# A change to a kernel

A Trainium2 kernel in Tile for eight cores. Each change is traced through the code before it is run; then its result is given, and at the end why.

## The inputs

From the reference program:

~~~python
D_MODEL = 1024
BATCH = 1
SEQ = 2048
DEPTH = 2
HGRN_HEADS = 4
HGRN_KEY = 128
HGRN_VAL = 128
HGRN_KW = HGRN_HEADS * HGRN_KEY
HGRN_VW = HGRN_HEADS * HGRN_VAL
HGRN_CHUNK = 64
POOL_WINDOWS = (2, 4, 8, 16)
POOL_GROUP = 128
POOL_WIDTH = POOL_GROUP * len(POOL_WINDOWS)
FOX_HEADS = 16
FOX_HEAD_DIM = 64
FOX_WIDTH = FOX_HEADS * FOX_HEAD_DIM
FOX_BLOCK = 128
EVEN_IN = 2 * HGRN_KW + 2 * HGRN_VW + 2 * POOL_WIDTH
EVEN_MIX = HGRN_VW + POOL_WIDTH
ODD_IN = 4 * FOX_WIDTH + FOX_HEADS
N_EVEN = (DEPTH + 1) // 2
N_ODD = DEPTH // 2
EPS = 1e-6
kernel_name = 'hybrid_hgrn2_pool_fox_adaln'
_drawn_inputs = setup_float32
def setup_float32(seed: int = 0) -> dict:
    key = jax.random.key(0)
    ks = jax.random.split(key, 16)
    nrm = jax.random.normal
    f32 = jnp.float32
    return {
        'x': nrm(ks[0], (BATCH, SEQ, D_MODEL), f32),
        'c': nrm(ks[1], (BATCH, D_MODEL), f32),
        'norm_g': 1.0 + 0.05 * nrm(ks[2], (DEPTH, D_MODEL), f32),
        'ada_w': 0.5 * D_MODEL ** -0.5 * nrm(ks[3], (DEPTH, D_MODEL, 3 * D_MODEL), f32),
        'ada_b': 0.02 * nrm(ks[4], (DEPTH, 3 * D_MODEL), f32),
        'hgrn_lb': 0.1 * nrm(ks[5], (DEPTH + 1, HGRN_KW), f32),
        'even_w_in': D_MODEL ** -0.5 * nrm(ks[6], (N_EVEN, D_MODEL, EVEN_IN), f32),
        'hgrn_onorm_g': 1.0 + 0.05 * nrm(ks[7], (N_EVEN, HGRN_VW), f32),
        'pool_w': POOL_GROUP ** -0.5 * nrm(ks[8], (N_EVEN, len(POOL_WINDOWS), POOL_GROUP, POOL_GROUP), f32),
        'pool_scale': 1.0 + 0.05 * nrm(ks[9], (N_EVEN, POOL_WIDTH), f32),
        'even_w_out': EVEN_MIX ** -0.5 * nrm(ks[10], (N_EVEN, EVEN_MIX, D_MODEL), f32),
        'odd_w_in': D_MODEL ** -0.5 * nrm(ks[11], (N_ODD, D_MODEL, ODD_IN), f32),
        'fox_b_f': jax.random.uniform(ks[12], (N_ODD, FOX_HEADS), f32, 1.0, 4.0),
        'fox_qnorm_g': 1.0 + 0.05 * nrm(ks[13], (N_ODD, FOX_HEAD_DIM), f32),
        'fox_knorm_g': 1.0 + 0.05 * nrm(ks[14], (N_ODD, FOX_HEAD_DIM), f32),
        'odd_w_out': FOX_WIDTH ** -0.5 * nrm(ks[15], (N_ODD, FOX_WIDTH, D_MODEL), f32),
    }
def setup_float32(seed=0):
    import zlib
    import numpy as np
    out = dict(_drawn_inputs(seed))
    spreads = {}
    factors = {'norm_g': 2.843,
     'ada_b': 3.086,
     'hgrn_lb': 7.319,
     'hgrn_onorm_g': 7.71,
     'pool_scale': 8.0,
     'fox_qnorm_g': 8.0,
     'fox_knorm_g': 8.0}
    for name, (base, spread) in spreads.items():
        noise = np.random.default_rng([zlib.crc32(name.encode()), seed]).standard_normal(out[name].shape)
        drawn = base * np.exp(spread * noise) if base else spread * noise
        out[name] = __import__('jax').numpy.asarray(drawn.astype(out[name].dtype))
    for name, factor in factors.items():
        out[name] = (out[name] * factor).astype(out[name].dtype)
    return out
def setup_inputs():
    return {k: jnp.asarray(v).astype(jnp.bfloat16) for k, v in setup_float32(0).items()}
~~~

## The kernel

This version passes the check below. Parts that the changes do not touch are left out, as marked.

~~~python
import numpy as np
import ml_dtypes
import concourse.bass as bass
from concourse import mybir
from concourse.kernels.custom_comms.mesh import tile_mesh_allgather_device, tile_mesh_alltoall_device
F32 = mybir.dt.float32
BF = mybir.dt.bfloat16
FP = mybir.dt.float16
U16 = mybir.dt.uint16
AF = mybir.ActivationFunctionType
ALU = mybir.AluOpType
AX = mybir.AxisListType
EPS = 1e-6
ALL = ("core_a", "core_b", "hbm")
GROUPS = [list(range(8))]
LEVELS = (64, 32, 16)
NIMG = 6
def input_shard_spec():
    return {"ada_w": (None, None, ALL), "ada_b": (None, ALL)}
def _consts():
    p = np.arange(128)[:, None]
    f = np.arange(128)[None, :]
# ... lines 23 to 36 left out
    tab = np.zeros((8, 128, 80), np.float32)
# ... lines 38 to 49 left out
def kernel(tc, ins, outs):
# ... lines 51 to 55 left out
    tab_d = nc.inline_tensor(tab_np, name="tab")
    def seq(after, before, why):
        tc.add_manual_dep(after.ins, before.ins.name,
                          mybir.DependencyInfo(mybir.DependencyClass.NoSync, mybir.DependencyReason.DATA), reason=why)
    big = []
    def big_dma(dst, src, gate=None, **kw):
        d = sp.dma_start(out=dst, in_=src, **kw)
        sync = mybir.DependencyInfo(mybir.DependencyClass.Sync, mybir.DependencyReason.DATA)
        if len(big) >= 3:
            tc.add_manual_dep(d.ins, big[-3].ins.name, sync, reason="window")
        if gate:
            tc.add_manual_dep(d.ins, gate.pop().ins.name, sync, reason="gate")
        big.append(d)
        return d
    pid = sp.partition_id()
    def lnexp(after):
        t = act.preload_act_table_set("natural_log_exp_and_others")
        if after is not None:
            seq(t, after, "table set")
        return t
    lnexp(None)
    with tc.tile_pool(name="keep", bufs=1) as keep:
        wp_cm = tc.tile_pool(name="wp", bufs=1)
        wp = wp_cm.__enter__()
        def wload(src, n=512, gate=None):
            t = wp.tile([128, 8, n], BF, name="wcol", bufs=8)
            v = src.rearrange("(k p) c -> p k c", p=128)
            for kh in range(2):
                big_dma(t[:, kh * 4:kh * 4 + 4, :], v[:, kh * 4:kh * 4 + 4, :], gate=gate)
            return t
        xa = keep.tile([128, 2, 1024], BF, name="xa")
        xh = keep.tile([16, 1024], BF, name="xh")
        x2 = ins["x"][0]
        ida = keep.tile([128, 256], U16, name="ida")
        img = keep.tile([128, NIMG * 128], U16, name="img_sb")
        tab = keep.tile([128, 80], F32, name="tab_sb")
        prm = keep.tile([64, 128], BF, name="prm")
        dve.memset(prm[:], 0.0)
        rows = {}
        r0 = 0
        def prow(eng, name, ap, n, width=128, off=0):
            nonlocal r0
            eng.dma_start(out=prm[r0:r0 + n, off:off + width], in_=ap)
            rows[name] = r0
            r0 += n
# ... lines 101 to 129 left out
        ones_b = keep.tile([128, 128], BF, name="ones_b")
        dve.memset(ones_b[:], 1.0)
        eps_t = keep.tile([128, 1], F32, name="eps_t")
        dve.memset(eps_t[:], EPS)
        prf = keep.tile([128, 64], F32, name="prf")
        modg = [keep.tile([128, 8, 3], F32, name=f"modg{l}") for l in range(2)]
        mod = keep.tile([128, 2, 24], F32, name="mod")
        gs = keep.tile([128, 2, 8], F32, name="gs")
        xT = keep.tile([128, 8, 256], BF, name="xT")
        x1T = keep.tile([128, 8, 256], F32, name="x1T")
        h1T = keep.tile([128, 8, 256], FP, name="h1T")
        xsq = keep.tile([128, 8, 256], BF, name="xsq")
        rb = keep.tile([128, 256], F32, name="rb")
        onesf = keep.tile([128, 256], BF, name="onesf")
        dve.memset(onesf[:], 1.0)
        pw = keep.tile([128, 4, 128], BF, name="pw")
        wfl = keep.tile([128, 8, 32], BF, name="wfl")
        cmask = keep.tile([128, 512], BF, name="cmask")
        dve.memset(cmask[:, 0:384], 0.0)
        dve.tensor_copy(out=cmask[:, 384:512], in_=negu)
        gbs = keep.tile([128, 1024], F32, name="gbs")
        w1 = {}
        wo0, wo1 = [], []
        def loads0(after):
            gate = [after]
            for name, off in (("q", 0), ("i", 1024), ("u", 2048), ("gb", 2560), ("ga", 1536)):
                w0[name] = wload(ins["even_w_in"][0, :, off:off + 512], gate=gate)
            big_dma(pw[:], ins["pool_w"][0].rearrange("g c d -> c g d"))
            for hf in range(2):
                wo0.append(wload(ins["even_w_out"][0, :, hf * 512:hf * 512 + 512]))
        def loads1(after):
            gate = [after]
            for d in range(2):
                big_dma(wfl[:, :, d * 16:d * 16 + 16], ins["odd_w_in"][0, :, 4096:4112].rearrange("(k p) c -> p k c", p=128), gate=gate,
                        allow_slow_non_contiguous=True)
            for name, off in (("k", 1024), ("q", 0), ("v", 2048), ("g", 3072)):
                w1[name] = [wload(ins["odd_w_in"][0, :, off + hf * 512:off + hf * 512 + 512], gate=gate) for hf in range(2)]
            for hf in range(2):
                wo1.append(wload(ins["odd_w_out"][0, :, hf * 512:hf * 512 + 512]))
        with tc.tile_pool(name="l0", bufs=1) as l0:
            hT = [l0.tile([128, 272], FP, name=f"hT{k}") for k in range(8)]
            with tc.psum_pool(name="ps0", bufs=1) as ps0, tc.tile_pool(name="xnp", bufs=1) as xnp:
                prt = ps0.tile([128, 64], BF, name="prt")
# ... lines 173 to 175 left out
                ex = keep.tile([128, 8], F32, name="ex")
# ... lines 177 to 179 left out
                cond = keep.tile([128, 8], FP, name="cond")
                dve.tensor_tensor(cond[:], cfull, ex[:], ALU.mult)
                mps = ps0.tile([128, 8], F32, name="mps")
                mmine = keep.tile([128, 2, 3], F32, name="mmine")
                def ada(l):
                    for j in range(3):
                        for k in range(8):
                            pe.matmul(mps[:, l * 3 + j:l * 3 + j + 1], adw[l][:, k, j * 128:j * 128 + 128], cond[:, k:k + 1],
                                      start=(k == 0), stop=(k == 7))
                    dve.tensor_tensor(mmine[:, l, :], mps[:, l * 3:l * 3 + 3], prf[:, rows["ada_b"] + l * 3:rows["ada_b"] + l * 3 + 3], ALU.add)
                    tile_mesh_allgather_device(tc, modg[l][:], mmine[:, l, :], "R p f -> S p R f", replica_groups=GROUPS)
                ada(0)
                ss = xnp.tile([128, 4], F32, name="ss")
                sqj = xnp.tile([128, 1024], BF, name="sqj")
# ... lines 194 to 196 left out
                xhf = xnp.tile([16, 1024], BF, name="xhf")
                dve.tensor_tensor(xhf[:], xh[:], xh[:], ALU.mult)
                dve.tensor_reduce(ss[0:16, 2:3], xhf[:], AX.X, ALU.add)
                rinv = xnp.tile([128, 4], F32, name="rinv")
                act.activation(rinv[:], ss[:], AF.Ln, scale=1.0 / 1024, bias=eps_t[:])
                act.activation(rinv[:], rinv[:], AF.Exp, scale=-0.5)
                xn = xnp.tile([128, 2, 1024], FP, name="xn")
                xnh = xnp.tile([16, 1024], FP, name="xnh")
# ... lines 205 to 207 left out
                tps = [ps0.tile([128, 1024], FP, name=f"tp{i}") for i in range(3)]
                txs = [ps0.tile([128, 1024], BF, name=f"tx{i}") for i in range(2)]
# ... lines 210 to 214 left out
                def modulation(l):
                    m = dve.tensor_copy(out=mod[:, l, :].rearrange("p (r j) -> p r j", j=3), in_=modg[l][:])
                    dve.scalar_tensor_tensor(gs[:, l, :], mod[:, l, 8:16], 1.0, prf[:, rows["norm_g"] + 8 * l:rows["norm_g"] + 8 * l + 8],
                                             ALU.add, ALU.mult)
                    return m
# ... lines 220 to 239 left out
                lmx = keep.tile([128, 4], F32, name="lmx")
                dve.tensor_tensor(lmx[:], lbp[:, 0, :], lbp[:, 1, :], ALU.max)
                dve.tensor_tensor(lmx[:], lmx[:], lbp[:, 2, :], ALU.max)
                lex = keep.tile([128, 3, 4], F32, name="lex")
# ... lines 244 to 246 left out
                lsum = keep.tile([128, 4], F32, name="lsum")
# ... lines 248 to 250 left out
                lb = keep.tile([128, 4], F32, name="lb")
                dve.tensor_tensor(lb[:], lex[:, 0, :], lsum[:], ALU.mult)
                omlb = keep.tile([128, 4], F32, name="omlb")
                dve.tensor_scalar(omlb[:], lb[:], -1.0, 1.0, ALU.mult, ALU.add)
                nomlb = keep.tile([128, 4], F32, name="nomlb")
                dve.tensor_scalar(nomlb[:], lb[:], 1.0, -1.0, ALU.mult, ALU.add)
            sf = l0.tile([128, 4, 256], F32, name="sf")
            sga = l0.tile([128, 4, 256], F32, name="sga")
            sgb = l0.tile([128, 4, 256], F32, name="sgb")
            vv = l0.tile([128, 2, 512], BF, name="vv")
            qq = l0.tile([128, 4, 256], BF, name="qq")
            uu = l0.tile([128, 4, 272], F32, name="uu")
            mixed = l0.tile([128, 8, 256], BF, name="mixed")
            psA_cm = tc.psum_pool(name="psA", bufs=1)
            psA = psA_cm.__enter__()
            def bank(tag, shape, dt=F32):
                return psA.tile(shape, dt, name="b" + tag, tag=tag, bufs=2 if tag == "C" else 3)
            def proj_fm(wt, c2, tag="B"):
                ps = bank(tag, [128, 2, 256])
                for c in range(2):
                    for k in range(8):
                        pe.matmul(ps[:, c, :], wt[:, k, (c2 * 2 + c) * 128:(c2 * 2 + c) * 128 + 128], hT[k][:, 16:272],
                                  start=(k == 0), stop=(k == 7))
                return ps
            def sigmoid(dst, src):
                act.activation(dst, src, AF.Exp, scale=-1.0)
                dve.tensor_scalar(dst, dst, 1.0e18, 1.0, ALU.min, ALU.add)
                act.activation(dst, dst, AF.Ln)
                return act.activation(dst, dst, AF.Exp, scale=-1.0)
            lf = l0.tile([128, 4, 256], F32, name="lf")
            key = l0.tile([128, 4, 256], BF, name="key")
            cum = l0.tile([128, 4, 256], F32, name="cum")
            kd = l0.tile([128, 4, 256], BF, name="kd")
            snd = l0.tile([128, 520], BF, name="snd")
# ... lines 285 to 300 left out
            ed = l0.tile([128, 4, 256], BF, name="ed", bufs=2)
# ... lines 302 to 306 left out
            kdT = l0.tile([128, 8, 128], BF, name="kdT")
# ... lines 308 to 315 left out
            rcv = l0.tile([128, 8, 520], BF, name="rcv")
            def flat(t):
                return t[:].rearrange("p h t -> p (h t)")
            dls = {}
            for hw in LEVELS:
                nb = 1024 // (2 * hw)
                dl = l0.tile([128, 4, 256], F32, name="dl", bufs=4)
# ... lines 323 to 330 left out
            db = l0.tile([128, 4, 256], F32, name="db", tag="dl", bufs=4)
# ... lines 332 to 334 left out
            SC = l0.tile([128, 8, 128], BF, name="SC")
            dve.memset(SC[:], 0.0)
            ops = [bank("C", [128, 2, 256]) for _ in range(2)]
            XS = l0.tile([128, 4, 128], BF, name="XS")
            ncm = l0.tile([128, 4], F32, name="ncm")
            dve.tensor_scalar(ncm[:], cum[:, :, 127], -1.0, None, ALU.mult)
            el = l0.tile([128, 4, 256], BF, name="el", tag="ed", bufs=2)
            xl = l0.tile([128, 4, 256], BF, name="xl", bufs=2)
# ... lines 343 to 351 left out
            for c2 in range(2):
                ps = bank("B", [128, 272])
                for k in range(8):
                    pe.matmul(ps[:], w0["u"][:, k, c2 * 128:c2 * 128 + 128], hT[k][:], start=(k == 0), stop=(k == 7))
                act.copy(uu[:, c2, :], ps[:])
            lps = [bank("A", [128, 4, 128]) for _ in range(2)]
            for hw in LEVELS:
                el = l0.tile([128, 4, 256], BF, name="el", tag="ed", bufs=2)
                act.activation(el[:], dls[hw][:], AF.Exp)
                xl = l0.tile([128, 4, 256], BF, name="xl", bufs=2)
                def v3(t):
                    return flat(t).rearrange("p (b w) -> p b w", w=2 * hw)
                dve.tensor_tensor(v3(xl)[:, :, 0:hw], v3(el)[:, :, 0:hw], v3(key)[:, :, 0:hw], ALU.mult)
                dve.tensor_tensor(v3(xl)[:, :, hw:], v3(el)[:, :, hw:], v3(qq)[:, :, hw:], ALU.mult)
                for b in range(8):
                    o = (b % 2) * 128
                    if hw == 64:
                        xb = xl[:, b // 2, o:o + 128]
                        pe.matmul(lps[b // 4][:, b % 4, :], xb, xb, start=True, stop=True, skip_group_check=True)
                    else:
                        for s in range(0, 128, 2 * hw):
                            pe.matmul(lps[b // 4][s:s + hw, b % 4, s + hw:s + 2 * hw], xl[:, b // 2, o + s:o + s + hw],
                                      xl[:, b // 2, o + s + hw:o + s + 2 * hw], start=True, stop=True, skip_group_check=True,
                                      tile_position=(0, s))
            for i2 in range(2):
                dve.copy_predicated(SC[:, i2 * 4:i2 * 4 + 4, :], lev_mask.unsqueeze(1).to_broadcast([128, 4, 128]), lps[i2][:])
            for c2 in range(2, 4):
                ps = bank("B", [128, 272])
                for k in range(8):
                    pe.matmul(ps[:], w0["u"][:, k, c2 * 128:c2 * 128 + 128], hT[k][:], start=(k == 0), stop=(k == 7))
                act.copy(uu[:, c2, :], ps[:])
            dve.tensor_scalar(uu[:, :, 0:16], uu[:, :, 0:16], tab[:, 8:9], None, ALU.mult)
            eb = l0.tile([128, 4, 256], BF, name="eb", tag="ed", bufs=2)
            act.activation(eb[:], db[:], AF.Exp)
            xq = l0.tile([128, 4, 256], BF, name="xq")
            dve.tensor_tensor(xq[:], eb[:], qq[:], ALU.mult)
            en = l0.tile([128, 4, 256], BF, name="en", tag="ed", bufs=2)
            act.activation(en[:], db[:], AF.Exp, scale=-1.0)
            xk = l0.tile([128, 4, 256], BF, name="xk")
            dve.tensor_tensor(xk[:], en[:], key[:], ALU.mult)
            lps = [bank("A", [128, 4, 128]) for _ in range(2)]
            for b in range(8):
# ... lines 394 to 397 left out
            def gate(nm, sg, prm_name):
                for c2 in range(2):
                    ps = proj_fm(w0[nm], c2)
                    sigmoid(sg[:, c2 * 2:c2 * 2 + 2, :], ps[:])
                    for c in range(2):
                        h = c2 * 2 + c
                        dve.scalar_tensor_tensor(sg[:, h, :], ps[:, c, :], prf[:, rows[prm_name] + h:rows[prm_name] + h + 1],
                                                 sg[:, h, :], ALU.mult, ALU.mult)
            gate("gb", sgb, "pscale")
            pl = l0.tile([128, 4, 256], BF, name="pl")
            cur = uu
            for gi, w in enumerate((2, 4, 8, 16)):
                nx = l0.tile([128, 4, 272], F32, name="nx", tag="dl", bufs=4)
                d = w // 2
                pool_e.tensor_tensor(nx[:, gi:, w - 1:], cur[:, gi:, w - 1:], cur[:, gi:, w - 1 - d:272 - d], ALU.add)
                dve.tensor_tensor(nx[:, gi, 16:32], nx[:, gi, 16:32], tab[:, 16 + 16 * gi:32 + 16 * gi], ALU.mult)
                dve.scalar_tensor_tensor(pl[:, gi, :], nx[:, gi, 16:], 1.0 / w, uu[:, gi, 16:], ALU.mult, ALU.subtract)
                cur = nx
            with tc.high_priority():
                qe = l0.tile([128, 4, 256], BF, name="qe")
                ec = l0.tile([128, 4, 256], BF, name="ec", tag="ed", bufs=2)
                act.activation(ec[:], cum[:], AF.Exp)
                dve.tensor_tensor(qe[:], ec[:], qq[:], ALU.mult)
                Lm = l0.tile([128, 8, 4], F32, name="Lm")
                lm_i = dve.tensor_tensor(Lm[:], rcv[:, :, 512:516], rcv[:, :, 516:520], ALU.add)
                loads1(lm_i)
                dve.tensor_tensor(Lm[:], Lm[:], tab[:, 0:8].unsqueeze(2).to_broadcast([128, 8, 4]), ALU.mult)
                W = l0.tile([128, 8, 4], F32, name="W")
                dve.memset(W[:], 0.0)
                for j in range(5, -1, -1):
                    dve.tensor_tensor(W[:, j, :], W[:, j + 1, :], Lm[:, j + 1, :], ALU.add)
                act.activation(W[:], W[:], AF.Exp)
                dve.tensor_tensor(W[:, 0:7, :], W[:, 0:7, :], tab[:, 0:7].unsqueeze(2).to_broadcast([128, 7, 4]), ALU.mult)
                Sb = l0.tile([128, 4, 128], BF, name="Sb")
                Sps = bank("B", [128, 4, 128])
                for h in range(4):
                    hv = slice(h * 128, h * 128 + 128)
                    Wd = l0.tile([128, 7, 128], BF, name="Wd", bufs=2)
                    for j in range(7):
                        dve.tensor_scalar(Wd[:, j, :], ident_b, W[:, j, h:h + 1], None, ALU.mult)
                        pe.matmul(Sps[:, h, :], Wd[:, j, :], rcv[:, j, hv], start=(j == 0), stop=(j == 6))
                    act.copy(Sb[:, h, :], Sps[:, h, :])
# ... lines 440 to 447 left out
            for g2 in range(2):
# ... lines 449 to 451 left out
                dve.tensor_tensor(mixed[:, 4 + g2 * 2:6 + g2 * 2, :], ps[:], sgb[:, g2 * 2:g2 * 2 + 2, :], ALU.mult)
            pso = [bank("B" if i < 3 else "A", [128, 2, 256]) for i in range(4)]
            def outp(kk, first):
                for j in range(8):
                    for n_, k in enumerate(kk):
                        pe.matmul(pso[j // 2][:, j % 2, :], wo0[j // 4][:, k, (j % 4) * 128:(j % 4) * 128 + 128], mixed[:, k, :],
                                  start=(first and n_ == 0 and j % 2 == 0), stop=(not first and n_ == len(kk) - 1), skip_group_check=True)
                    if not first:
                        dve.scalar_tensor_tensor(x1T[:, j, :], pso[j // 2][:, j % 2, :], mod[:, 0, 16 + j:17 + j], xT[:, j, :], ALU.mult, ALU.add)
            outp(range(4, 8), True)
            osq = l0.tile([128, 4, 256], BF, name="osq")
            orr = l0.tile([128, 4, 256], F32, name="orr", tag="dl", bufs=4)
            for c2 in range(2):
                cs = slice(c2 * 2, c2 * 2 + 2)
                nps = bank("A", [128, 2, 256])
                act.activation(osq[:, cs, :], ops[c2][:], AF.Square)
                pe.matmul(nps[:], ones_b[:], osq[:, cs, :], start=True, stop=True)
                act.activation(orr[:, cs, :], nps[:], AF.Ln, scale=1.0 / 128, bias=eps_t[:])
                act.activation(orr[:, cs, :], orr[:, cs, :], AF.Exp, scale=-0.5)
                dve.tensor_tensor(sga[:, cs, :], sga[:, cs, :], orr[:, cs, :], ALU.mult)
                dve.tensor_tensor(mixed[:, cs, :], ops[c2][:], sga[:, cs, :], ALU.mult)
            outp(range(0, 4), False)
        l1_cm = tc.tile_pool(name="l1", bufs=1, reuse_waits="tile")
        l1 = l1_cm.__enter__()
        x1h = l1.tile([128, 8, 256], FP, name="x1h")
        KS = l1.tile([64, 8, 2, 256], FP, name="KS")
        QS = l1.tile([64, 8, 2, 256], FP, name="QS")
        VS = l1.tile([128, 8, 2, 2, 66], BF, name="VS")
        KK = l1.tile([97, 8, 2, 256], FP, name="KK")
        QQ = l1.tile([97, 8, 2, 256], FP, name="QQ")
        VA = l1.tile([128, 8, 2, 2, 66], BF, name="VA")
        sg1 = l1.tile([128, 8, 256], BF, name="sg1")
        with tc.tile_pool(name="l1t", bufs=1, reuse_waits="tile") as lt:
            nps = bank("C", [128, 256])
            for j in range(8):
                act.activation(xsq[:, j, :], x1T[:, j, :], AF.Square)
                pe.matmul(nps[:], ones_b[:], xsq[:, j, :], start=(j == 0), stop=(j == 7))
            act.activation(rb[:], nps[:], AF.Ln, scale=1.0 / 1024, bias=eps_t[:])
            act.activation(rb[:], rb[:], AF.Exp, scale=-0.5)
            for j in range(8):
                tmp = lt.tile([128, 256], F32, name="tmp", bufs=3)
                dve.tensor_tensor(tmp[:], x1T[:, j, :], rb[:], ALU.mult)
                h1_i = act.activation(h1T[:, j, :], tmp[:], AF.Identity, scale=gs[:, 1, j:j + 1], bias=mod[:, 1, j:j + 1])
            P = slice(64, 96)
            fps = bank("C", [128, 256])
# ... lines 497 to 499 left out
            with tc.high_priority():
                az = lt.tile([128, 256], F32, name="az")
                mz = lt.tile([128, 256], F32, name="mz")
                act.activation(az[P, :], fps[P, :], AF.Abs, bias=bf_c)
                act.activation(az[P, :], az[P, :], AF.Exp, scale=-1.0)
                act.activation(az[P, :], az[P, :], AF.Ln, bias=1.0)
                dve.tensor_scalar(mz[P, :], fps[P, :], bf_c, 0.0, ALU.add, ALU.min)
                dve.tensor_tensor(mz[P, :], mz[P, :], az[P, :], ALU.subtract)
                cf = lt.tile([128, 256], F32, name="cf")
                dve.tensor_tensor_scan(cf[P, :], onesf[P, :], mz[P, :], 0.0, ALU.mult, ALU.add)
                tot = lt.tile([128, 2], F32, name="tot")
                dve.memset(tot[:], 0.0)
                dve.tensor_copy(out=tot[P, 0:1], in_=cf[P, 255:256])
                totg = lt.tile([128, 8, 2], F32, name="totg")
                tile_mesh_allgather_device(tc, totg[:], tot[:], "R p f -> S p R f", replica_groups=GROUPS)
                tm = lt.tile([128, 8], F32, name="tm")
                dve.tensor_tensor(tm[P, :], totg[P, :, 0], tab[P, 0:8], ALU.mult)
                offs = lt.tile([128, 1], F32, name="offs")
                dve.tensor_reduce(offs[P, :], tm[P, :], AX.X, ALU.add)
                ncf = lt.tile([128, 256], F32, name="ncf")
                dve.tensor_scalar(ncf[P, :], cf[P, :], offs[P, :], -1.0 / 16, ALU.add, ALU.mult)
                nhi = lt.tile([128, 256], FP, name="nhi")
                dve.tensor_copy(out=nhi[P, :], in_=ncf[P, :])
                dve.tensor_scalar(ncf[P, :], ncf[P, :], tab[P, 10:11], None, ALU.mult)
                nsd = lt.tile([128, 256], FP, name="nsd")
                dve.scalar_tensor_tensor(nsd[P, :], nhi[P, :], tab[P, 9:10], ncf[P, :], ALU.mult, ALU.add)
                for h in range(2):
                    tile_mesh_allgather_device(tc, KK[P, :, h, :], nsd[P, :], "R p f -> S p R f", replica_groups=GROUPS)
            for h in range(2):
                dve.tensor_scalar(QQ[P, :, h, :], onesf[P, :].unsqueeze(1).to_broadcast([32, 8, 256]), tab[P, 11 + h:12 + h], None, ALU.mult)
            pool_e.memset(KK[96:97, :, :, :], -16.0)
            pool_e.memset(VS[:, :, :, :, 64:66], 1.0)
            pool_e.tensor_copy(out=x1h[:], in_=x1T[:])
            def qk(wt, dst, gname, gscale):
                gcol = lt.tile([128, 1], F32, name="gcol", bufs=2)
                dve.tensor_scalar(gcol[:], prf[:, rows[gname]:rows[gname] + 1], gscale, None, ALU.mult)
                for c2 in range(4):
                    ps = bank("B", [128, 2, 256])
                    for c in range(2):
                        for k in range(8):
                            pe.matmul(ps[:, c, :], wt[c2 // 2][:, k, (c2 % 2 * 2 + c) * 128:(c2 % 2 * 2 + c) * 128 + 128], h1T[:, k, :],
                                      start=(k == 0), stop=(k == 7))
                    sq = lt.tile([128, 2, 256], BF, name="sq", bufs=2)
                    act.activation(sq[:], ps[:], AF.Square)
                    ns = bank("A", [128, 2, 256])
                    pe.matmul(ns[:], blk1, sq[:], start=True, stop=True)
                    ri = lt.tile([128, 2, 256], F32, name="ri", bufs=2)
                    act.activation(ri[:], ns[:], AF.Ln, scale=1.0 / 64, bias=eps_t[:])
                    li = act.activation(ri[:], ri[:], AF.Exp, scale=-0.5)
                    for hh in range(2):
                        s = slice(hh * 64, hh * 64 + 64)
                        dve.scalar_tensor_tensor(dst[0:64, c2 * 2:c2 * 2 + 2, hh, :], ps[s], gcol[s], ri[s], ALU.mult, ALU.mult)
                return li
            qk(w1["k"], KS, "kg", 1.0)
            tile_mesh_alltoall_device(tc, KK[0:64].rearrange("p c h t -> p c (h t)"), KS[:].rearrange("p c h t -> p c (h t)"), replica_groups=GROUPS)
            qk(w1["q"], QS, "qg", 0.125)
            tile_mesh_alltoall_device(tc, QQ[0:64].rearrange("p c h t -> p c (h t)"), QS[:].rearrange("p c h t -> p c (h t)"), replica_groups=GROUPS)
            for a in range(2):
                for hf in range(2):
                    ps = bank("B", [128, 512])
                    for k in range(8):
                        pe.matmul(ps[:], h1T[:, k, a * 128:a * 128 + 128], w1["v"][hf][:, k, :],
                                  start=(k == 0), stop=(k == 7))
                    act.copy(VS[:, hf * 4:hf * 4 + 4, a, :, 0:64], ps[:].rearrange("p (c h d) -> p c h d", d=64, h=2))
            tile_mesh_alltoall_device(tc, VA[:].rearrange("p c a h d -> p c (a h d)"), VS[:].rearrange("p c a h d -> p c (a h d)"), replica_groups=GROUPS)
            dg = lt.tile([128, 8, 128], FP, name="dg")
            onesh = lt.tile([128, 128], FP, name="onesh")
            dve.memset(onesh[:], 1.0)
            for hf in range(2):
                gb = bank("C", [128, 512])
                for j in range(4):
                    d_i = dve.tensor_scalar(dg[:, hf * 4 + j, :], ident_h, mod[:, 1, 16 + hf * 4 + j:17 + hf * 4 + j], None, ALU.mult)
                    tc.add_manual_dep(d_i.ins, h1_i.ins.name, mybir.DependencyInfo(mybir.DependencyClass.Sync, mybir.DependencyReason.DATA),
                                      reason="after the norm")
                    pe.matmul(gb[:, j * 128:j * 128 + 128], onesh[:], dg[:, hf * 4 + j, :], start=True, stop=True)
                act.copy(gbs[:, hf * 512:hf * 512 + 512], gb[:])
        with tc.tile_pool(name="att", bufs=1, reuse_waits="tile") as at:
            OT = [at.tile([128, 8, 128], BF, name=f"OT{p}") for p in range(2)]
            OR = [at.tile([128, 8, 128], BF, name=f"OR{p}") for p in range(2)]
            def ktok(h, lo, n, np_):
                if n <= 256 - lo % 256:
                    return KK[0:np_, lo // 256, h, lo % 256:lo % 256 + n]
                return KK[0:np_, lo // 256:(lo + n) // 256, h, :]
            wg = [t[:].bitcast(FP) for t in wo1]
            sgs = [(0, 0), (0, 1), (0, 2), (0, 3), (1, 3), (1, 2), (1, 1), (1, 0)]
            NS = len(sgs)
            mxs, mhs, Os, PTs, Ons = {}, {}, {}, {}, {}
            def p1_chunks(n):
                p, s_ = sgs[n]
                return [(n, b, c, h, min(512, (4 * s_ + p + 2 * b + 1) * 128 - c * 512))
                        for b in range(2) for c in range((4 * s_ + p + 2 * b) // 4 + 1) for h in range(2)]
            def emit_p1(n, b, c, h, w):
                p, s_ = sgs[n]
                i0 = 4 * s_ + p
                if n not in mxs:
                    mxs[n] = at.tile([128, 2, 2, 4], F32, name="mx", bufs=3)
                    if i0 // 4 != (i0 + 2) // 4:
                        dve.memset(mxs[n][:], -1.0e30)
                mx = mxs[n]
                i = i0 + 2 * b
                S = bank("A", [128, 512])
                q_l = QQ[0:96, i // 2, h, p * 128:p * 128 + 128]
                parts = [(0, 256), (256, 128)] if w == 384 else [(0, w)]
                for si, (a0, wd) in enumerate(parts):
                    pe.matmul(S[:, a0:a0 + wd], q_l, ktok(h, c * 512 + a0, wd, 96), start=(si == 0), stop=True, skip_group_check=True)
                if c == i // 4:
                    sj = at.tile([128, 512], BF, name="sj", bufs=2)
                    dve.tensor_tensor_reduce(out=sj[:, 0:w], in0=S[:, 0:w], in1=cmask[:, 512 - w:512], scale=1.0,
                                             scalar=-1.0e30, op0=ALU.add, op1=ALU.max, accum_out=mx[:, b, h, c:c + 1])
                else:
                    dve.tensor_reduce(mx[:, b, h, c:c + 1], S[:, 0:w], AX.X, ALU.max)
            def emit_m(n):
                p, s_ = sgs[n]
                mc = at.tile([128, 2, 2], F32, name="mc", bufs=2)
                dve.tensor_reduce(mc[:], mxs[n][:, :, :, 0:(4 * s_ + p + 2) // 4 + 1], AX.X, ALU.max)
                mhs[n] = at.tile([128, 2, 2], FP, name="mh", bufs=3)
                dve.tensor_scalar(mhs[n][:], mc[:], 1.0 / 16, None, ALU.mult)
            def emit_R(n):
                p, s_ = sgs[n]
                R = bank("B", [128, 2, 2, 128])
                for h in range(2):
                    for b in range(2):
                        pe.matmul(R[96:97, h, b, :], mhs[n][:, b, h:h + 1], ident_h, start=(h == 0 and b == 0), stop=True, tile_position=(0, 96),
                                  skip_group_check=True)
                act.copy(QQ[96:97, 2 * s_:2 * s_ + 2, :, p * 128:p * 128 + 128].rearrange("o r h t -> o h r t"), R[96:97])
            def emit_ST(n, j):
                p, s_ = sgs[n]
                i0 = 4 * s_ + p
                ST = bank("B", [128, 512])
                PT = at.tile([128, 512], BF, name="PT", bufs=6)
                lst = []
                if j <= i0:
                    for h in range(2):
                        pe.matmul(ST[:, h * 256:h * 256 + 256], ktok(h, j * 128, 128, 97), QQ[0:97, 2 * s_:2 * s_ + 2, h, p * 128:p * 128 + 128],
                                  start=(h == 0), stop=True, skip_group_check=True)
                        if j == i0:
                            pe.matmul(ST[:, h * 256:h * 256 + 128], id256, negl, start=False, stop=True, skip_group_check=True)
                        for b in range(2):
                            lst.append((j, b, h, slice(h * 256 + b * 128, h * 256 + b * 128 + 128)))
                else:
                    for jj in range(2):
                        for h in range(2):
                            o = (jj * 2 + h) * 128
                            pe.matmul(ST[:, o:o + 128], ktok(h, (j + jj) * 128, 128, 97), QQ[0:97, 2 * s_ + 1, h, p * 128:p * 128 + 128],
                                      start=(jj == 0 and h == 0), stop=True, skip_group_check=True)
                            if jj == 1:
                                pe.matmul(ST[:, o:o + 128], id256, negl, start=False, stop=True, skip_group_check=True)
                            lst.append((j + jj, 1, h, slice(o, o + 128)))
                e = act.activation(PT[:], ST[:], AF.Exp)
                if n == 1 and j == 0:
                    for hf in range(2):
                        for k in range(8):
                            g = pool_e.tensor_tensor(wg[hf][:, k, :], wo1[hf][:, k, :], gbs[:, hf * 512:hf * 512 + 512], ALU.mult)
                            tc.add_manual_dep(g.ins, e.ins.name, mybir.DependencyInfo(mybir.DependencyClass.Sync, mybir.DependencyReason.DATA),
                                              reason="after the exchanges")
                PTs[n, j] = (PT, lst)
            def emit_PV(n, j):
                if n not in Os:
                    Os[n] = bank("C", [128, 2, 2, 65])
                PT, lst = PTs[n, j]
                for (jk, b, h, sl) in lst:
                    pe.matmul(Os[n][:, b, h, :], PT[:, sl], VA[:, jk // 2, jk % 2, h, 0:65], start=(jk == 0 and b == 0 and h == 0),
                              stop=True, skip_group_check=True)
            def emit_N(n):
                O = Os[n]
                rec = at.tile([128, 2, 2, 1], F32, name="rec", bufs=2)
                dve.reciprocal(rec[:], O[:, :, :, 64:65])
                Ons[n] = at.tile([128, 2, 2, 64], BF, name="On", bufs=2)
                dve.tensor_tensor(Ons[n][:], O[:, :, :, 0:64], rec[:].to_broadcast([128, 2, 2, 64]), ALU.mult)
            def emit_T(n):
                p, s_ = sgs[n]
                T = bank("B", [128, 2, 128], BF)
                for b in range(2):
                    pe.transpose(T[:, b, :], Ons[n][:, b, :, :].rearrange("p h d -> p (h d)"), ident_b)
                act.copy(OT[p][:, 2 * s_:2 * s_ + 2, :], T[:])
            def tail_send(p):
                tile_mesh_alltoall_device(tc, OR[p][:], OT[p][:], replica_groups=GROUPS)
            ogs = {}
            def tail_og(p):
                ogs[p] = at.tile([128, 8, 128], BF, name="og", bufs=2)
                dve.tensor_tensor(ogs[p][:], OR[p][:], sg1[:, :, p * 128:p * 128 + 128], ALU.mult)
            def tail_Y(p, hf):
                Y = bank("B", [128, 512])
                for j in range(4):
                    pe.matmul(Y[:, j * 128:j * 128 + 128], x1h[:, hf * 4 + j, p * 128:p * 128 + 128], ident_h,
                              start=(j == 0), stop=False, skip_group_check=True)
                for k in range(8):
                    pe.matmul(Y[:], ogs[p][:, k, :], wg[hf][:, k, :], start=False, stop=(k == 7), skip_group_check=True)
                fin = at.tile([128, 512], BF, name="fin", bufs=2)
                act.copy(fin[:], Y[:])
                full = wp.tile([128, 8, 512], BF, name="full", tag="wcol", bufs=8)
                tile_mesh_allgather_device(tc, full[:], fin[:], "R p f -> S p R f", replica_groups=GROUPS)
                sp.dma_start(out=out[0].rearrange("(r a p) f -> a p r f", p=128, a=2)[p, :, :, hf * 512:hf * 512 + 512], in_=full[:])
            def emit_G(c2):
                ps = bank("B", [128, 2, 256])
                for c in range(2):
                    for k in range(8):
                        pe.matmul(ps[:, c, :], w1["g"][c2 // 2][:, k, (c2 % 2 * 2 + c) * 128:(c2 % 2 * 2 + c) * 128 + 128], h1T[:, k, :],
                                  start=(k == 0), stop=(k == 7))
                graw = at.tile([128, 2, 256], FP, name="graw", bufs=2)
                act.copy(graw[:], ps[:])
                sgt = at.tile([128, 2, 256], F32, name="sgt", bufs=2)
                sigmoid(sgt[:], graw[:])
                dve.tensor_tensor(sg1[:, c2 * 2:c2 * 2 + 2, :], graw[:], sgt[:], ALU.mult)
            LAT = 0.2
            t_pe = t_dve = t_act = 0.0
            s_free = [0.0] * 3
            st_free = [0.0] * 3
            chunks = [ch for n in range(NS) for ch in p1_chunks(n)]
            left1 = [len(p1_chunks(n)) for n in range(NS)]
            sts = [(n, j) for n in range(NS) for j in range(4 * sgs[n][1] + sgs[n][0] + 2)]
            left2 = [4 * s_ + p + 2 for p, s_ in sgs]
            m_done, r_done, on_done, exp_done = {}, {}, {}, {}
            pvs, todo_R, todo_T, todo_Y = [], [], [], []
            todo_G = [0, 1, 2, 3]
            while chunks or sts or pvs or todo_R or todo_T or todo_Y or todo_G:
                cand = []
                if todo_T:
                    cand.append((max(on_done[todo_T[0]] + LAT, min(st_free)), 0, "T"))
                if todo_R:
                    cand.append((max(m_done[todo_R[0]] + LAT, min(st_free)), 1, "R"))
                if sts and sts[0][0] in r_done and len(pvs) < 5:
                    cand.append((max(r_done[sts[0][0]] + LAT, min(st_free)), 2, "ST"))
                if chunks:
                    cand.append((min(s_free), 3, "P1"))
                if pvs:
                    cand.append((exp_done[pvs[0]] + LAT, 4, "PV"))
                if todo_Y:
                    cand.append((max(todo_Y[0][0], min(st_free)), 2.5, "Y"))
                if todo_G:
                    cand.append((min(st_free), 6, "G"))
                _, _, kind = min((max(c[0], t_pe), c[1], c[2]) for c in cand)
                start = max(t_pe, [c[0] for c in cand if c[2] == kind][0])
                if kind == "T":
                    n = todo_T.pop(0)
                    emit_T(n)
                    t_pe = start + 0.12
                    t_act = max(t_act, t_pe + LAT) + 0.27
                    st_free[st_free.index(min(st_free))] = t_act + LAT
                    if n == 3:
                        tail_send(0)
                        tail_og(0)
                        todo_Y += [(t_act + 5.0, 0), (t_act + 7.5, 1)]
                elif kind == "R":
                    n = todo_R.pop(0)
                    emit_R(n)
                    t_pe = start + 0.25
                    t_act = max(t_act, t_pe + LAT) + 0.48
                    st_free[st_free.index(min(st_free))] = t_act + LAT
                    r_done[n] = t_act
                elif kind == "ST":
                    n, j = sts.pop(0)
                    emit_ST(n, j)
                    t_pe = start + 0.24
                    t_act = max(t_act, t_pe + LAT) + 0.48
                    st_free[st_free.index(min(st_free))] = t_act + LAT
                    exp_done[n, j] = t_act
                    pvs.append((n, j))
                elif kind == "P1":
                    ch = chunks.pop(0)
                    emit_p1(*ch)
                    t_pe = start + 0.24 * ch[4] / 512
                    t_dve = max(t_dve, t_pe + LAT) + 0.06 + 0.54 * ch[4] / 512
                    s_free[s_free.index(min(s_free))] = t_dve + LAT
                    n = ch[0]
                    left1[n] -= 1
                    if left1[n] == 0:
                        emit_m(n)
                        t_dve += 0.35
                        m_done[n] = t_dve
                        todo_R.append(n)
                elif kind == "G":
                    emit_G(todo_G.pop(0))
                    t_pe = start + 2.1
                    t_act = max(t_act, t_pe + LAT) + 2.0
                    st_free[st_free.index(min(st_free))] = t_act - 1.5 + LAT
                elif kind == "PV":
                    n, j = pvs.pop(0)
                    emit_PV(n, j)
                    t_pe = start + 0.13
                    left2[n] -= 1
                    if left2[n] == 0:
                        emit_N(n)
                        t_dve = max(t_dve, t_pe + LAT) + 0.6
                        on_done[n] = t_dve
                        todo_T.append(n)
                else:
                    _, hf = todo_Y.pop(0)
                    tail_Y(0, hf)
                    t_pe = start + 2.2
                    t_act = max(t_act, t_pe + LAT) + 0.48
                    st_free[st_free.index(min(st_free))] = t_act + LAT
            tail_send(1)
            tail_og(1)
            for hf in range(2):
                tail_Y(1, hf)
        psA_cm.__exit__(None, None, None)
        l1_cm.__exit__(None, None, None)
        wp_cm.__exit__(None, None, None)
~~~

## The check

Each version is built for the chip and then run in the instruction-level simulator with its race detector on. The run must end, and the outputs must be finite and agree with the reference within bounds. A version can fail by a data race, a semaphore race, a deadlock, NaN or inf, wrong values, a read of memory that it has not written, or a refusal by the build. The simulator fills memory that was never written with NaN and refuses most reads of bytes that still belong to an earlier tile. Tile gives a tile its slot at its first write; tiles of one tag take their slots in the order in which the code first writes them, while other ready work may be reordered; a deadlock over slots is found when the kernel is built. The race detector takes semaphore waits and drains, with what follows from them, as order. Queue order serves between TensorE's matmuls and transposes, except in the row-tile case below; on another engine it does not order a compute instruction's write after an earlier compute instruction's read, whatever the distance. It also counts as data races, when nothing orders them, two engines on one PSUM bank and 32-partition quadrant, reads included; two matmuls from different row tiles of one tiling mode into one bank and quadrant; and two Pool instructions in which different Q7 cores both read or both write the same 16 partitions, the cores being counted from each operand's start partition. A wait on an engine's compute instruction covers its earlier compute instructions. Most reads of SBUF or PSUM bytes last written under another tensor's name are refused, padding included.

## Change 1, to the kernel above

~~~diff
--- before.py
+++ after.py
@@ -522,7 +522,7 @@
                 dve.tensor_copy(out=nhi[P, :], in_=ncf[P, :])
                 dve.tensor_scalar(ncf[P, :], ncf[P, :], tab[P, 10:11], None, ALU.mult)
                 nsd = lt.tile([128, 256], FP, name="nsd")
-                dve.scalar_tensor_tensor(nsd[P, :], nhi[P, :], tab[P, 9:10], ncf[P, :], ALU.mult, ALU.add)
+                ns_i = dve.scalar_tensor_tensor(nsd[P, :], nhi[P, :], tab[P, 9:10], ncf[P, :], ALU.mult, ALU.add)
                 for h in range(2):
                     tile_mesh_allgather_device(tc, KK[P, :, h, :], nsd[P, :], "R p f -> S p R f", replica_groups=GROUPS)
             for h in range(2):
@@ -548,7 +548,9 @@
                     li = act.activation(ri[:], ri[:], AF.Exp, scale=-0.5)
                     for hh in range(2):
                         s = slice(hh * 64, hh * 64 + 64)
-                        dve.scalar_tensor_tensor(dst[0:64, c2 * 2:c2 * 2 + 2, hh, :], ps[s], gcol[s], ri[s], ALU.mult, ALU.mult)
+                        kq_i = dve.scalar_tensor_tensor(dst[0:64, c2 * 2:c2 * 2 + 2, hh, :], ps[s], gcol[s], ri[s], ALU.mult, ALU.mult)
+                        if c2 == 1 and hh == 0 and gname == "kg":
+                            seq(kq_i, ns_i, "forget gates first")
                 return li
             qk(w1["k"], KS, "kg", 1.0)
             tile_mesh_alltoall_device(tc, KK[0:64].rearrange("p c h t -> p c (h t)"), KS[:].rearrange("p c h t -> p c (h t)"), replica_groups=GROUPS)
@@ -699,8 +701,11 @@
                 graw = at.tile([128, 2, 256], FP, name="graw", bufs=2)
                 act.copy(graw[:], ps[:])
                 sgt = at.tile([128, 2, 256], F32, name="sgt", bufs=2)
-                sigmoid(sgt[:], graw[:])
-                dve.tensor_tensor(sg1[:, c2 * 2:c2 * 2 + 2, :], graw[:], sgt[:], ALU.mult)
+                return [(0, lambda: act.activation(sgt[:], graw[:], AF.Exp, scale=-1.0)),
+                        (1, lambda: dve.tensor_scalar(sgt[:], sgt[:], 1.0e18, 1.0, ALU.min, ALU.add)),
+                        (0, lambda: act.activation(sgt[:], sgt[:], AF.Ln)),
+                        (0, lambda: act.activation(sgt[:], sgt[:], AF.Exp, scale=-1.0)),
+                        (1, lambda: dve.tensor_tensor(sg1[:, c2 * 2:c2 * 2 + 2, :], graw[:], sgt[:], ALU.mult))]
             LAT = 0.2
             t_pe = t_dve = t_act = 0.0
             s_free = [0.0] * 3
@@ -712,7 +717,23 @@
             m_done, r_done, on_done, exp_done = {}, {}, {}, {}
             pvs, todo_R, todo_T, todo_Y = [], [], [], []
             todo_G = [0, 1, 2, 3]
-            while chunks or sts or pvs or todo_R or todo_T or todo_Y or todo_G:
+            later = []
+            ms = tc.manual_schedule(engines={mybir.EngineType.PE, mybir.EngineType.Activation, mybir.EngineType.DVE})
+            ms.__enter__()
+            while chunks or sts or pvs or todo_R or todo_T or todo_Y or todo_G or later:
+                later.sort(key=lambda e: e[0])
+                while later and (later[0][0] <= max(t_pe, min(t_act, t_dve)) or not (chunks or sts or pvs or todo_R or todo_T or todo_Y or todo_G)):
+                    t0, eng, fn, nxt = later.pop(0)
+                    if eng == 0:
+                        t_act = max(t_act, t0) + 0.5
+                        done = t_act
+                    else:
+                        t_dve = max(t_dve, t0) + 0.5
+                        done = t_dve
+                    fn()
+                    if nxt:
+                        later.append((done + LAT, nxt[0][0], nxt[0][1], nxt[1:]))
+                        later.sort(key=lambda e: e[0])
                 cand = []
                 if todo_T:
                     cand.append((max(on_done[todo_T[0]] + LAT, min(st_free)), 0, "T"))
@@ -726,39 +747,41 @@
                     cand.append((exp_done[pvs[0]] + LAT, 4, "PV"))
                 if todo_Y:
                     cand.append((max(todo_Y[0][0], min(st_free)), 2.5, "Y"))
-                if todo_G:
+                if todo_G and len(later) < 2:
                     cand.append((min(st_free), 6, "G"))
+                if not cand:
+                    continue
                 _, _, kind = min((max(c[0], t_pe), c[1], c[2]) for c in cand)
                 start = max(t_pe, [c[0] for c in cand if c[2] == kind][0])
+                def st_slot(cost):
+                    global_t = max(t_act, t_pe + LAT) + cost
+                    st_free[st_free.index(min(st_free))] = global_t + LAT
+                    return global_t
                 if kind == "T":
                     n = todo_T.pop(0)
                     emit_T(n)
-                    t_pe = start + 0.12
-                    t_act = max(t_act, t_pe + LAT) + 0.27
-                    st_free[st_free.index(min(st_free))] = t_act + LAT
+                    t_pe = start + 0.13
+                    t_act = st_slot(0.27)
                     if n == 3:
                         tail_send(0)
-                        tail_og(0)
-                        todo_Y += [(t_act + 5.0, 0), (t_act + 7.5, 1)]
+                        todo_Y += [(t_act + 4.5, 0), (t_act + 4.5, 1)]
                 elif kind == "R":
                     n = todo_R.pop(0)
                     emit_R(n)
-                    t_pe = start + 0.25
-                    t_act = max(t_act, t_pe + LAT) + 0.48
-                    st_free[st_free.index(min(st_free))] = t_act + LAT
+                    t_pe = start + 0.27
+                    t_act = st_slot(0.48)
                     r_done[n] = t_act
                 elif kind == "ST":
                     n, j = sts.pop(0)
                     emit_ST(n, j)
-                    t_pe = start + 0.24
-                    t_act = max(t_act, t_pe + LAT) + 0.48
-                    st_free[st_free.index(min(st_free))] = t_act + LAT
+                    t_pe = start + 0.27
+                    t_act = st_slot(0.48)
                     exp_done[n, j] = t_act
                     pvs.append((n, j))
                 elif kind == "P1":
                     ch = chunks.pop(0)
                     emit_p1(*ch)
-                    t_pe = start + 0.24 * ch[4] / 512
+                    t_pe = start + 0.263 * ch[4] / 512
                     t_dve = max(t_dve, t_pe + LAT) + 0.06 + 0.54 * ch[4] / 512
                     s_free[s_free.index(min(s_free))] = t_dve + LAT
                     n = ch[0]
@@ -769,26 +792,30 @@
                         m_done[n] = t_dve
                         todo_R.append(n)
                 elif kind == "G":
-                    emit_G(todo_G.pop(0))
+                    stages = emit_G(todo_G.pop(0))
                     t_pe = start + 2.1
-                    t_act = max(t_act, t_pe + LAT) + 2.0
-                    st_free[st_free.index(min(st_free))] = t_act - 1.5 + LAT
+                    t_act = st_slot(0.48)
+                    later.append((t_act, stages[0][0], stages[0][1], stages[1:]))
                 elif kind == "PV":
                     n, j = pvs.pop(0)
                     emit_PV(n, j)
-                    t_pe = start + 0.13
+                    t_pe = start + 0.14
                     left2[n] -= 1
                     if left2[n] == 0:
-                        emit_N(n)
                         t_dve = max(t_dve, t_pe + LAT) + 0.6
                         on_done[n] = t_dve
+                        emit_N(n)
                         todo_T.append(n)
                 else:
                     _, hf = todo_Y.pop(0)
+                    if hf == 0:
+                        tail_og(0)
+                        t_dve = t_dve + 0.6
+                        start = max(start, t_dve + LAT)
                     tail_Y(0, hf)
-                    t_pe = start + 2.2
-                    t_act = max(t_act, t_pe + LAT) + 0.48
-                    st_free[st_free.index(min(st_free))] = t_act + LAT
+                    t_pe = start + 2.4
+                    t_act = st_slot(0.48)
+            ms.__exit__(None, None, None)
             tail_send(1)
             tail_og(1)
             for hf in range(2):
~~~

### Trace

1. The diff, hunk by hunk.
- H1 names the `nsd` write `ns_i`.
- H2 names the write of `dst[0:64, ...]` `kq_i` and adds a NoSync edge `seq(kq_i, ns_i, ...)` for key block `c2 == 1`, `hh == 0`.
- H3 makes `emit_G` return five deferred closures over `graw` and `sgt` (both bufs=2) and `sg1`.
- H4 opens `tc.manual_schedule` over PE, Activation and DVE, and adds the list `later`.
- H5 limits G to `len(later) < 2`, adds `if not cand: continue` and `st_slot`, and changes cost numbers. It takes `tail_og(0)` out of the T branch; H6 puts it just before the first `tail_Y(0, 0)`.
- H6 starts G chains from `later`, puts `emit_N` after its clock update, and closes the manual schedule before `tail_send(1)`.

2. H1 and H2: is the edge pointed the right way, and can it close a cycle? `def seq(after, before, why)` makes its first argument depend on its second, so the K write follows `nsd`. Both are on DVE. `ns_i` needs `ncf`, `nhi`, `offs`, `totg`, `tot`, `cf`, `fps`, and before them `h1T`; none of these reads `KS`. `fps` is in tag "C", while the waiting K block holds tags "B" and "A" and one `ri`. On ACT, the `ri` of block 3 needs a free slot of its tag, and the slot of block 1 waits for `kq_i`. The `az` activations take nothing from `ri`, are earlier in the code, and are under `tc.high_priority()`. The `totg` exchange needs each core's `tot`, written before the edge on every core. The condition names `"kg"`, so the Q call adds nothing. No cycle follows from the printed lines; 497 to 499, which fill `fps`, are left out.

3. H3: do the closures hold the right tiles? `graw`, `sgt` and `c2` are locals of one call, so each chain has its own. The inner loop variables `c` and `k` are not captured. `graw` is written by `act.copy(graw[:], ps[:])` at once, so the "B" bank is released by an instruction emitted immediately. `sgt` is first written by stage 0 (Exp), rewritten by DVE, then Ln and Exp, then read by the product into `sg1`. The sequence equals the body of `sigmoid` plus the product. Same values, same operand memories (SBUF).

4. H3 with H4: fixed issue order turns a slot mistake into a deadlock. Can a third `graw` be written before the first is last read? G is a candidate only with `len(later) < 2`, and each live chain holds exactly one entry, because `later.pop(0)` is followed by an append when `nxt` is non-empty. At most two chains live after a G.

Does the older always finish first? Each stage i of both chains is on one engine, whose clock only grows. The younger chain's stage i-1 ends at least 0.5 after the older's, so its next entry is later and sorts behind. First in, first out, and two slots suffice for both tags. When the third G is written, chain 1 has already emitted its last reader.

5. Other tags under fixed order.
- "A": each `S` is read by the DVE instruction that `emit_p1` emits next.
- "B": `R`, `ST`, `T`, G and `Y` each get their ACT read in the same emitter.
- "C": `Os[n]` begins at the first PV of n, and `emit_N(n)` is emitted at its last; `pvs` is FIFO, so one is open at a time against two slots.
- PT: ST needs `len(pvs) < 5`, so five are pending against six slots.
- `mx`: groups run in order and `emit_m(n)` comes at the last chunk.
- `mh`, 3 slots: R has priority 1 and becomes ready 0.2 after its m, while another group needs several chunks of about 0.6 each. m(n+3) does not precede R(n).
- `On`, 2 slots: T has priority 0 and takes the first moment after `on_done`; the next two groups need many PVs.

The queues thus follow one sequential emission in which every reader precedes the third or later reuse. That order is itself a legal execution, so PE, ACT and DVE do not wait in a ring.

6. The loop clock by hand, for G. Group 0 has four chunks, widths 128, 128, 384, 384. Three P1 leave `t_pe` = 0.329 and `s_free` = 0.661, 0.856, 1.321. P1 is next at 0.661, G at 0.329, so G0 starts: `t_pe` = 2.429, `t_act` = 3.109, `later` = [3.109].

The fourth chunk ends group 0, with `t_dve` = 3.641. Two 512-wide chunks of group 1 bring `t_pe` to 3.152 and `t_dve` to 4.841. Stage 0 then runs (3.109 ≤ 3.152), next entry 3.809. G1 starts at 3.152, as P1 is not free before 3.491; `t_pe` = 5.252. Stage 1 follows, `t_dve` = 5.341. Each pair of chains closes within several units, so the four G chains end in the teens.

7. Does moved `tail_og(0)` read all of `sg1`? It reads all eight rows of one half, so all four chains must be emitted first. T of n = 3 needs groups 0 to 3: 4 + 8 + 12 + 16 = 40 chunks, above 20 units on `t_dve`, then its scores and PVs, and Y waits another 4.5. By step 6 the chains are done by then. `OR[0]` is written by `tail_send(0)`, emitted earlier at T(3). `tail_og(1)` comes after the loop, which does not end while `later` holds anything.

8. Can the Python loop spin at `if not cand: continue`? It needs no chunks, PVs or other work, with two entries in `later` and `todo_G` non-empty, since the drain clause asks that `todo_G` be empty. Groups 4 to 7 still have 40 chunks after G is exhausted, so this does not occur. With only `later` left, the `or not (...)` clause drains it.

9. Do the blocking points cross between cores? DVE stops at `tail_og(0)` until the exchange lands, and PE stops at Y behind it. The exchange needs every core's `OT[0]`, emitted earlier in the same order on every core. `wg` is written by `pool_e` after the exp of ST(1, 0), before Y(0); Pool is not in the fixed set. `full` takes "wcol" slots: by then K, Q and V weights have been read, and G's as well. `fin` has two slots, and its third writer waits only for the first gather.

10. Names: `st_slot` reads `t_act` and `t_pe` of the enclosing function, and returns before assignment. `later` tuples have four fields as popped. `emit_N` after the clock update changes no operand. The operands of the scheduling call are three engines of the core. The ordering semaphores remain Tile's, so removed lines take no explicit wait with them.

11. Forecast: no fault was followed to a failure. The riskiest new access is `tail_og(0)` reading `sg1` written by deferred stages; the Y delay after T(3) closes it. Slot deadlock comes next, closed by `len(later) < 2`. Some doubt stays with how the builder combines the fixed order with the exchange helpers. A pass is expected.

Verdict before the run: it passes the check (chance of passing: 82 in 100).

### Result

The version passed the check.

## Why change 1 passed

A near version deadlocked:

~~~text
concourse.bass_interp.DeadlockException: Deadlock detected!
Tile graw_1571 (needed by I-1572, InstTensorCopy from kernel.py::702) is waiting for a slot of tag 'graw' (without tag= or offset=, a tile's tag is its name) of pool 'att' (bufs=2); all of that tag's slots are held by graw_1494, graw_1531.
Tile bB_1614 (needed by I-1615, InstMatmult from kernel.py::699) is waiting for a slot of tag 'B' of pool 'psA' (bufs=3); all of that tag's slots are held by bB_1554, bB_1576, bB_1583.
If the tiles on a line above must be live at the same time, raise bufs= for their tag or give some of them another tag.
[cut]
~~~

From that version to this one:

~~~diff
--- before.py
+++ after.py
@@ -748,5 +748,5 @@
                 if todo_Y:
                     cand.append((max(todo_Y[0][0], min(st_free)), 2.5, "Y"))
-                if todo_G:
+                if todo_G and len(later) < 2:
                     cand.append((min(st_free), 6, "G"))
                 if not cand:
~~~

The riskiest place is the deferred G chain under `tc.manual_schedule`. `emit_G` writes `graw` at once and leaves its readers (stages 0 and 4) in `later`, while `graw` and `sgt` have `bufs=2`. `if todo_G and len(later) < 2:` keeps it right. Every live chain holds exactly one entry in `later`, so a new G starts with at most one chain open. A third `graw` is written only after the last reader of an earlier one has been emitted.

The near version differs by that condition alone, and its message names this case. `graw_1571`, needed by I-1572, finds both slots held by `graw_1494` and `graw_1531`. The deciding rule, from the message and Tile's slot rule, is that a tile waits while every slot of its tag is held. ACT has its order fixed, so the older chains' remaining ACT stages likely stand behind I-1572.

The "B" line follows. The ids fit `bB_1554` as the third G's bank: 16 matmuls, then 1571 and 1572. `bB_1576` and `bB_1583` likely wait for ACT reads queued behind. I-1615 is then likely the fourth G's first matmul. That version is stopped with no program, so nothing reaches a chip.

The trace in hindsight. The forecast was right. Step 4 decided it, and step 11 named the same line against a slot deadlock.

Step 6 is false in "Stage 0 then runs (3.109 ≤ 3.152)". After group 0's fourth chunk, `min(t_act, t_dve)` is min(3.109, 3.641) = 3.109, so stage 0 is emitted there, before the two 512-wide chunks. The next entry, 3.809, and the rest stand.

"end in the teens" in step 6 was estimated, and steps 7 and 8 lean on it. The Y delay is only a clock figure, not a dependency on `sg1`. The pass settles that order, and the doubt about the exchange helpers. Step 2 rested partly on the left-out lines that fill `fps`. It also wrongly says that the waiting K block holds tag "A": only the Ln reads `ns`, and the Ln does not wait for the edge. Its conclusion stands. Step 5 leaves out that R and T also wait for `min(st_free)`, so neither always starts at the moment it gives; the pass settles its slot counts.

To carry over. When a change splits an emitter into deferred stages under a fixed engine order, count how many chains can be open when the next one writes its first tile, and compare that with `bufs` of the tiles whose readers are deferred.
